# A change to a kernel

A Trainium2 kernel in raw Bass. Each change is traced through the code before it is run; then its result is given, and at the end why.

## The inputs

From the reference program:

~~~python
D_MODEL = 1024
BATCH = 1
SEQ = 256
DEPTH = 2
GRID_W = 64
CTX_LEN = 256
N_MIXERS = 3
N_HEADS = 16
N_KV_HEADS = 4
HEAD_DIM = D_MODEL // N_HEADS
Q_PER_KV = N_HEADS // N_KV_HEADS
QKV_DIM = (N_HEADS + 2 * N_KV_HEADS) * HEAD_DIM
ATTN_SCALE = HEAD_DIM ** -0.5
ROPE_THETA = 10000.0
BLOCK_Q = 128
WINDOW = 128
NA_WIN_H = 8
NA_WIN_W = 16
N_GROUPS = 4
EXPERTS_PER_GROUP = 8
N_EXPERTS = N_GROUPS * EXPERTS_PER_GROUP
TOP_K_IN_GROUP = 2
EXPERT_HIDDEN = D_MODEL // 2
MOE_BLOCK = 128
NORM_EPS = 1e-6
NEG_INF = -1e30
N_A_LAYERS = (DEPTH + N_MIXERS - 1) // N_MIXERS
N_B_LAYERS = (DEPTH + N_MIXERS - 2) // N_MIXERS
N_C_LAYERS = DEPTH // N_MIXERS
CHUNK = 64
BRANCH_W = 512
N_BRANCH = 3
EPS = 1e-6
SG_BLOCK = 128
SG_GROUPS = 4
SG_GROUP_W = BRANCH_W // SG_GROUPS
MLA_HEADS = 8
MLA_NOPE = 64
MLA_ROPE = 32
MLA_QK = MLA_NOPE + MLA_ROPE
MLA_V = 64
MLA_Q_RANK = 256
MLA_KV_RANK = 128
Q_BLOCK = 128
GLA_HEADS = 4
GLA_DK = 64
GLA_DV = 128
GLA_GATE_RANK = 16
GLA_TAU = 16.0
def setup_inputs(seed=0):
    out = dict(first_inputs(seed))
    for name, value in second_inputs(seed + 1).items():
        if name != "x":
            out[name + "_2"] = value
    return out
def setup_inputs(seed=0):
    import zlib
    import numpy as np
    out = dict(_drawn_inputs(seed))
    spreads = {}
    factors = {'g_attn': 5.827,
     'sink_a': 8.0,
     'gq_b': 8.0,
     'gk_b': 8.0,
     'b_group': 7.531,
     'b_router': 4.623,
     'sg_ln_g_2': 8.0,
     'sg_ln_b_2': 8.0,
     'sg_b_2': 8.0,
     'mla_cq_g_2': 8.0,
     'mla_ckv_g_2': 8.0,
     'mla_q_g_2': 8.0,
     'mla_k_g_2': 8.0,
     'gla_b_gate_2': 2.77,
     'gla_o_g_2': 6.323}
    for name, (base, spread) in spreads.items():
        noise = np.random.default_rng([zlib.crc32(name.encode()), seed]).standard_normal(out[name].shape)
        drawn = base * np.exp(spread * noise) if base else spread * noise
        out[name] = __import__('jax').numpy.asarray(drawn.astype(out[name].dtype))
    for name, factor in factors.items():
        out[name] = (out[name] * factor).astype(out[name].dtype)
    return out
~~~

## The kernel

This version passes the check below. Parts that the changes do not touch are left out, as marked.

~~~python
from contextlib import ExitStack
import concourse.bass as bass
from concourse import mybir
F32 = mybir.dt.float32
I32 = mybir.dt.int32
BF16 = mybir.dt.bfloat16
ALU = mybir.AluOpType
ACT = mybir.ActivationFunctionType
AX = mybir.AxisListType.X
P = 128
D = 1024
KD = D // P
NT = 4
LAT = 2
# ... lines 15 to 19 left out
EPS = 1e-6
# ... lines 21 to 32 left out
MH, MN, MR, MV = 8, 64, 32, 64
# ... lines 34 to 46 left out
C_GATE = C_ZC + GH * GV
BRANCHES = 3
# ... lines 49 to 67 left out
    def due(sem, n=1):
        taken[sem.name] = (taken[sem.name] if sem.name in taken else 0) + n
        return taken[sem.name]
    def one(sem):
        given[sem.name] = so_far(sem) + 1
        return 1
    def so_far(sem):
        return given[sem.name] if sem.name in given else 0
    return due, one, so_far
def build(nc, t, out):
    ctx = ExitStack()
    with ctx:
# ... lines 80 to 90 left out
        big = sb("big", [P, ACTV])
# ... lines 92 to 100 left out
        def cut(a, n, *dims, parts=P):
            v = big[0:parts, a:a + n]
            if len(dims) == 2:
                return v.rearrange("p (a b) -> p a b", a=dims[0])
            if len(dims) == 3:
                return v.rearrange("p (a b c) -> p a b c", a=dims[0], b=dims[1])
            return v
        def X(tile):
            return xl[:, tile, :] if tile < LAT else xc[:, tile - LAT, :]
# ... lines 110 to 150 left out
        R0 = 6144
# ... lines 152 to 174 left out
        HT2 = cut(0, 2048, KD, LAT * P)
        PROJ = cut(2048, 2 * C_GATE, LAT, C_GATE)
        R0 = 2048 + 2 * C_GATE
        LNG, LNB, CQG, CKVG = rt(BW), rt(BW), rt(QR), rt(KVR)
# ... lines 179 to 184 stand in the diff
        WUQ, WUKV = rt(2 * MH * MQK, 2, MH * MQK), rt(MH * (MN + MV))
        KVR_ = rt(2 * MH * (MN + MV), LAT, MH * (MN + MV))
        QK, SQ = rt(2 * MH * MQK, 2 * MH, MQK), rt(2 * MH * MQK, 2 * MH, MQK)
        assert R0 <= ACTV
# ... lines 189 to 194 left out
        R0 = WORK
# ... lines 196 to 201 left out
        assert R0 <= ACTV
        YT = [rt(4 * LAT * P, 4, LAT * P) for _ in range(2)]
        assert R0 <= ACTV
        R0 = WORK + BRANCHES * D
# ... lines 206 to 209 left out
        after = (LAT + 1) * BRANCHES * D
        T1 = spare[:, after:after + 2048].rearrange("p (k n) -> p k n", k=4)
        S12 = cut(2048 + 2 * C_GATE, 1024, 2, 512)
        S34 = spare[:, after + 2048:after + 3072].rearrange("p (s n) -> p s n", s=2)
# ... lines 214 to 219 stand in the diff
        def col(n):
            nonlocal s0
            s0 += n
            return small[:, s0 - n:s0]
        ss, rstd = col(8), col(8)
# ... lines 225 to 236 left out
        MT = [[col(16).rearrange("p (k s) -> p k s", k=KD) for _ in range(2)] for _ in range(2)]
        gT = col(40).rearrange("p (l k) -> p l k", l=5)
        gain = col(16).rearrange("p (l k) -> p l k", l=2)
        rtot, rden = col(2), col(2)
        eps2 = col(1)
# ... lines 242 to 245 left out
        BANK_F = (banks[2], banks[7], banks[6])
        w_in = [sem(f"weights_slot{i}") for i in range(SLOTS + 2)]
        s_unitA, s_unitD = sem("unit_for_scalar"), sem("unit_for_vector")
        s_outA, s_outD = sem("unit_taken_by_scalar"), sem("unit_taken_by_vector")
# ... lines 250 to 252 left out
        s_sum, s_root = sem("mean_squares_ready"), sem("roots_ready")
# ... lines 254 to 264 left out
        s_ss = sem("norm_sum")
# ... lines 266 to 299 left out
        s_v = sem("vector_chain")
        s_a = sem("scalar_chain")
        s_p2 = sem("second_vectors_loaded")
        s_rtot = sem("inverse_root_of_rows")
        s_bg = sem("gate_bias_loaded")
        s_fin, s_finA, s_finD = sem("beside_unit_ready"), sem("beside_unit_taken_by_scalar"), sem("beside_unit_taken_by_vector")
        s_mix, s_paired, s_gate = sem("mixed_weights_ready"), sem("paired_rows_scaled"), sem("gate_rows_ready")
        s_sig, s_sgd, s_mask = sem("gates_opened"), sem("spatial_rows_gated"), sem("mask_rows_loaded")
        s_dp, s_da = sem("vector_result_for_tensor"), sem("vector_result_for_scalar")
        s_ad = sem("scalar_result_for_vector")
# ... lines 310 to 325 left out
        for layer in range(2):
# ... lines 327 to 339 left out
            moe_at.append(len(stream))
# ... lines 341 to 345 left out
        LAST_IN = (C_GATE - 6 * 512) // 2
        IN_CHUNKS = [(c * 512, 512) for c in range(6)] + [(6 * 512 + i * LAST_IN, LAST_IN) for i in range(2)]
        IN_ORDER = (0, 1, 3, 2, 4, 5, 6, 7)
        HALF = KD // 2
# ... lines 350 to 362 stand in the diff
        STEPS = [(m, k) for m in range(len(BESIDE)) for k in range(BESIDE[m][3])]
        ENDS = [sum(b[3] for b in BESIDE[:m + 1]) for m in range(len(BESIDE))]
        BY_SCALAR = [b[0] in ("unit", "a11b11") for b in BESIDE]
        SCALAR_PER = sum(BY_SCALAR)
        VECTOR_PER = len(BESIDE) - SCALAR_PER
        F_BANK, F_BEHIND = [], []
        for m in range(2 * len(BESIDE)):
# ... lines 370 to 376 stand in the diff
            elif g == IN_PAIRS and name == "s1t1":
                F_BANK.append(2)
            else:
                F_BANK.append(F_BANK[into[0]] if into else 1 - F_BANK[-1] if m else 0)
            held = [i for i in range(m) if F_BANK[i] == F_BANK[m]]
            F_BEHIND.append(held[-1] if held else None)
        def beside_taken(n):
            layer, m = n // len(BESIDE), n % len(BESIDE)
            if BY_SCALAR[m]:
                return s_finA, layer * SCALAR_PER + sum(BY_SCALAR[:m + 1])
            return s_finD, layer * VECTOR_PER + m + 1 - sum(BY_SCALAR[:m + 1])
        def beside_index(layer, name, g):
            return layer * len(BESIDE) + [b[0:2] for b in BESIDE].index((name, g))
        def ended(a, b):
# ... lines 391 to 398 stand in the diff
                    kind, c = PAIRED[g][1 if name == "s3t3" else 0]
                    RELEASED.append((kind, layer, c))
        for layer in range(2):
            for c, n in [IN_CHUNKS[i] for i in IN_ORDER]:
# ... lines 403 to 455 left out
        def fill_items():
            items = [(q, k) for q in (1, 2, 3) for k in range(KD)]
# ... lines 458 to 466 left out
        marks = {}
        def quarters(layer, g):
            x, y, cols = PAIRED[g]
            vx, vy = (slot_view(slot_of[at[kind, layer, c]])[:, 0:KD * cols].rearrange("p (k n) -> p k n", k=KD)
                      for kind, c in (x, y))
            return vx[:, 0:4, :], vy[:, 0:4, :], vx[:, 4:8, :], vy[:, 4:8, :], cols
        def pair_rows(g):
            cols = PAIRED[g][2]
            if PAIRED[g][0][0] == "in":
                a = PAIRED[g][0][1]
                return [[PROJ[:, tile, a + c * cols:a + (c + 1) * cols] for c in range(2)] for tile in range(LAT)]
            a = PAIRED[g][0][1] * 512
# ... lines 479 to 485 stand in the diff
        def _(pe):
            due, one, so_far = counters()
            count = {"A": 0, "D": 0}
            o_units = [0]
            rings = {"A": (BANK_A, s_unitA, s_outA), "D": (BANK_D, s_unitD, s_outD)}
            def unit(which):
                bk, _, out_s = rings[which]
                n = count[which]
                count[which] += 1
                if n >= len(bk):
                    pe.wait_ge(out_s, n - len(bk) + 1)
                return bk[n % len(bk)] if "second" not in marks or which == "D" else bank_a(n)
            def taken(which):
                if count[which]:
                    pe.wait_ge(rings[which][2], count[which])
# ... lines 501 to 519 left out
            nc.tensor.transpose(unit("A")[:, 0:7 * KD], CROWS, ident[0:7 * KD, 0:7 * KD]).then_inc(s_unitA, 1)
# ... lines 521 to 879 left out
                    ins = nc.tensor.matmul(banks[6][:, 128:128 + 32 * n], C("before"), MS[:, a:b, :].rearrange("p t e -> p (t e)"),
                                           start=False, stop=True, skip_group_check=True)
# ... lines 882 to 917 left out
            def beside(layer, steps):
                for _ in range(steps):
                    m, k = STEPS[made[0] % len(STEPS)]
                    n = layer * len(BESIDE) + m
                    made[0] += 1
                    name, g, tile, ks = BESIDE[m]
                    u = BANK_F[F_BANK[n]]
                    if k == 0 and F_BEHIND[n] is not None:
                        pe.wait_ge(*beside_taken(F_BEHIND[n]))
                    if name == "unit":
                        c, cols = IN_CHUNKS[g]
                        w, at_ = weights(("in", layer, c))
                        ins = nc.tensor.matmul(u[:, 0:cols], HT2[:, k, tile * P:(tile + 1) * P],
                                               w[:, 0:KD * cols].rearrange("p (k n) -> p k n", k=KD)[:, k, :],
                                               start=(k == 0), stop=(k == ks - 1))
                        last_use[at_] = (s_fin, n + 1)
                    else:
                        x, y = (at[kind, layer, c] for kind, c in PAIRED[g][0:2])
                        b11, b12, b21, b22, cols = quarters(layer, g)
                        if k == 0 and name in ("a11b11", "a12b21"):
                            pe.wait_ge(w_in[slot_of[x]], 16 * arrival[x])
                        if k == 0 and name == "s4b22":
# ... lines 940 to 954 stand in the diff
                            last_use[y] = (s_fin, beside_index(layer, "s3t3", g) + 1)
                    if k == ks - 1:
                        ins.then_inc(s_fin, 1)
            def in_unit(layer, i, tile):
                c0, n = IN_CHUNKS[i]
                w, at_ = weights(("in", layer, c0))
                w = w[:, 0:KD * n].rearrange("p (k n) -> p k n", k=KD)
                u = unit("A")
                for k in range(KD):
                    ins = nc.tensor.matmul(u[:, 0:n], HT2[:, k, tile * P:(tile + 1) * P], w[:, k, :],
                                           start=(k == 0), stop=(k == KD - 1))
                ins.then_inc(s_unitA, 1)
                release(at_, "A")
                marks["in", layer, i, tile] = count["A"]
            def spatial(tile):
                pe.wait_ge(s_dp, due(s_dp))
# ... lines 971 to 975 left out
            def latents_turn(tile):
                pe.wait_ge(s_dp, due(s_dp))
# ... lines 978 to 990 left out
            def heads_turn():
                pe.wait_ge(s_dp, due(s_dp))
# ... lines 993 to 1006 left out
            def branch(layer, n, turned_at):
                pe.wait_ge(s_outA, turned_at)
# ... lines 1009 to 1021 left out
            rows_at = {}
            def rows_turn(layer, tile):
                pe.wait_ge(s_xr, 3 * NT + LAT + (tile + 1 if layer == 0 else 2 * LAT + tile + 1))
                turn_rows(X(tile), "AD")
                rows_at[tile] = count["A"], count["D"]
            def rows_turned(tile):
                pe.wait_ge(s_outA, rows_at[tile][0])
                pe.wait_ge(s_outD, rows_at[tile][1])
            last_block(1, (0,))
            last_block(1, (1,), (0,))
            rows_turn(0, 0)
# ... lines 1033 to 1045 stand in the diff
                    ins = nc.tensor.transpose(u[:, g * P:(g + 1) * P], SGW[:, g, :], ident)
                ins.then_inc(s_unitD, 1)
                for tile in range(LAT):
                    in_unit(layer, 3, tile)
                spatial(0)
                in_unit(layer, 2, 0)
                spatial(1)
                turned_at = latents_turn(0)
                in_unit(layer, 2, 1)
                pe.wait_ge(s_outA, turned_at)
# ... lines 1056 to 1059 left out
                pe.wait_ge(s_outA, turned_at)
# ... lines 1061 to 1065 left out
                for tile in range(LAT):
                    units = {}
                    n = P * (tile + 1)
                    for s in range(MH + 2):
# ... lines 1070 to 1073 left out
                        if 1 <= s <= MH:
                            h = s - 1
                            pe.wait_ge(s_outA, units[h])
# ... lines 1077 to 1095 left out
                            beside(layer, POINTS["heads"][tile])
# ... lines 1097 to 1176 left out
        def _(act):
            due, one, so_far = counters()
            count = {"A": 0}
# ... lines 1180 to 1197 left out
            def modulated_to_ht(layer, tiles):
                shift, scale = MT[layer]
                for tile in tiles:
                    u = take()
                    for k in range(4):
                        s = tile // LAT
                        ins = nc.scalar.activation(HT[:, k, tile * P:(tile + 1) * P], u[:, k * P:(k + 1) * P], ACT.Identity,
                                                   scale=scale[:, k, s:s + 1], bias=shift[:, k, s:s + 1])
# ... lines 1206 to 1211 left out
            for layer in range(2):
# ... lines 1213 to 1247 left out
                def probabilities(u):
# ... lines 1249 to 1253 left out
                    for r in range(2):
                        pr = PR[u % 3][:, r, :]
                        for i in range(2 if hh is None else 1):
                            n = 256 if hh is None else 512
                            h = 4 * g + 2 * (i if hh is None else hh) + r
                            ins = nc.scalar.activation(pr[:, i * n:(i + 1) * n], sc[r][:, i * n:(i + 1) * n], ACT.Exp,
                                                       bias=nm[:, h:h + 1], accum_out=rs[:, h:h + 1])
# ... lines 1261 to 1339 left out
            def ht2_out(tile, scale=None):
# ... lines 1341 to 1346 left out
                ins.then_inc(s_outA, 1)
            def sum_and_root(tile):
                act.wait_ge(s_xr, due(s_xr))
                nc.scalar.activation(junk[:, :], X(tile), ACT.Square, accum_out=ss[:, tile:tile + 1]).then_inc(s_a, one(s_a))
                act.wait_ge(s_a, so_far(s_a))
                nc.scalar.activation(rden[:, tile:tile + 1], ss[:, tile:tile + 1], ACT.Sqrt, scale=1.0 / D, bias=eps).then_inc(s_ss, 1)
            def weighted_sum(tile):
                act.wait_ge(s_xr, due(s_xr))
                nc.scalar.activation(junk[:, :], KVR_[:, tile, :], ACT.Square, accum_out=ss[:, 2 + tile:3 + tile]).then_inc(s_a, one(s_a))
                act.wait_ge(s_a, so_far(s_a))
                act.sem_inc(s_ss, 1)
            steps = [0]
            def beside(layer, n):
                first, steps[0] = steps[0], steps[0] + n
                for i in ended(first, steps[0]):
                    name, g, tile, _ = BESIDE[i % len(BESIDE)]
                    if name == "unit":
                        c, cols = IN_CHUNKS[g]
                        act.wait_ge(s_fin, i + 1)
                        nc.scalar.activation(PROJ[:, tile, c:c + cols], BANK_F[F_BANK[i]][:, 0:cols], ACT.Copy,
                                             scale=rtot[:, tile:tile + 1]).then_inc(s_finA, 1)
                    if name == "a11b11":
                        cols = PAIRED[g][2]
                        act.wait_ge(s_fin, i + 1)
                        nc.scalar.activation(ZS[:, 0, :] if g == IN_PAIRS else pair_rows(g)[1][0], BANK_F[F_BANK[i]][:, 0:cols], ACT.Copy).then_inc(s_finA, 1)
                    if name == "a12b21" and g == 1:
                        act.wait_ge(*beside_taken(beside_index(layer, "a22t4", 0)))
                        for tile in range(LAT):
                            v = PROJ[:, tile, IN_CHUNKS[6][0]:C_GATE]
                            nc.scalar.activation(v, v, ACT.Copy, scale=rtot[:, tile:tile + 1]).then_inc(s_paired, 1)
            def in_out(i, tile):
                c0, n = IN_CHUNKS[i]
                u = take()
                copy_out(PROJ[:, tile, c0:c0 + n], u[:, 0:n], rtot[:, tile:tile + 1])
# ... lines 1381 to 1390 left out
                    v = GS[tile][:, n * D:(n + 1) * D]
                    nc.scalar.activation(v, v, ACT.Sigmoid).then_inc(s_sig, 1)
            def branch_out(n):
                for tile in range(LAT):
# ... lines 1395 to 1418 stand in the diff
                in_out(3, 1)
                roots(hrs[:, 0:2])
                in_out(2, 0)
                roots(hrs[:, 0:2])
                latents_out(0)
                in_out(2, 1)
                act.wait_ge(s_outA, count["A"])
# ... lines 1426 to 1428 left out
                beside(layer, POINTS["rows"][0])
                roots(hrs[:, 0:2 * MH])
                beside(layer, POINTS["rows"][1])
                act.wait_ge(*beside_taken(beside_index(layer, "unit", 4) + 1))
                silu_rows(C_ZB)
                for tile in range(LAT):
                    n = P * (tile + 1)
                    for h in range(MH):
                        u = take()
                        act.wait_ge(s_max, due(s_max))
                        nc.scalar.activation(PR2[:, h % 2, 0:n], u[:, 0:n], ACT.Exp, bias=nm[:, h:h + 1], scale=MQK ** -0.5,
                                             accum_out=rs[:, h:h + 1]).then_inc(s_outA, 1)
                        beside(layer, POINTS["heads"][tile])
                act.wait_ge(s_paired, LAT * (layer + 1))
                silu_rows(C_ZC)
                for tile in range(LAT):
# ... lines 1445 to 1448 left out
                    nc.scalar.activation(LX[:, 0:256], LX[:, 0:256], ACT.Exp, scale=-1.0).then_inc(s_a, one(s_a))
                    act.wait_ge(s_a, so_far(s_a))
                    nc.scalar.activation(LX[:, 0:256], LX[:, 0:256], ACT.Ln, bias=1.0).then_inc(s_ad, 1)
# ... lines 1452 to 1456 left out
                    nc.scalar.activation(dec[0:GK, :], dec[0:GK, :], ACT.Exp).then_inc(s_ad, 1)
# ... lines 1458 to 1461 left out
                    beside(layer, POINTS["states"][tile])
# ... lines 1463 to 1468 left out
                open_gates(layer, 2)
                branch_out(2)
                for tile in range(LAT):
                    ht2_out(tile)
# ... lines 1473 to 1480 stand in the diff
            V = nc.vector
            count = {"D": 0}
            def take():
                count["D"] += 1
                dve.wait_ge(s_unitD, count["D"])
                return BANK_D[(count["D"] - 1) % len(BANK_D)]
            mark_at = [0]
            def mark():
                mark_at[0] = (mark_at[0] + 1) % 8
                return marks_col[:, mark_at[0]:mark_at[0] + 1]
            def note(sem):
                dve.wait_ge(s_outD, so_far(s_outD))
                V.memset(mark(), 0.0).then_inc(sem, one(sem))
            def bc(v, *shape):
                return v.to_broadcast(list(shape))
            def inverse_root(dst):
                dve.wait_ge(s_root, due(s_root))
                V.reciprocal(dst, dst).then_inc(s_v, one(s_v))
                dve.wait_ge(s_v, so_far(s_v))
            def ada_columns(layer):
                shift, scale = MT[layer]
# ... lines 1502 to 1508 left out
            def filled(q):
                dve.wait_ge(s_adak, marks["ada", q])
# ... lines 1511 to 1513 left out
                V.memset(mark(), 0.0).then_inc(s_ada, one(s_ada))
# ... lines 1515 to 1521 left out
            def x_there(tiles, s_there):
                dve.wait_ge(s_there, 16)
                for tile in tiles:
                    V.memset(ss[:, tile:tile + 1], 0.0).then_inc(s_xr, one(s_xr))
# ... lines 1526 to 1534 left out
            def normalized(tile):
                dve.wait_ge(s_ss, due(s_ss))
                V.reciprocal(rstd[:, tile:tile + 1], ss[:, tile:tile + 1]).then_inc(s_v, one(s_v))
# ... lines 1538 to 1540 left out
            def modulated_half(layer, tile):
                shift, scale = MT[layer]
# ... lines 1543 to 1896 left out
                    V.tensor_copy(mask16[:, 0, :], C("before"))
# ... lines 1898 to 2038 left out
            def ht2_out(tile, scale=None):
# ... lines 2040 to 2043 left out
                else:
                    V.tensor_tensor(dst, src, bc(scale[:, 4:8].unsqueeze(2), P, 4, P), ALU.mult).then_inc(s_outD, one(s_outD))
            def weighted(tile):
                V.tensor_tensor(KVR_[:, tile, :], X(tile), GF, ALU.mult).then_inc(s_xr, one(s_xr))
                dve.wait_ge(s_xr, so_far(s_xr))
            def inverse(dst, src):
                dve.wait_ge(s_ss, due(s_ss))
                V.reciprocal(dst, src).then_inc(s_v, one(s_v))
                dve.wait_ge(s_v, so_far(s_v))
            V.tensor_tensor(gain[:, 0, :], gT[:, 2, :], gT[:, 3, :], ALU.mult)
            V.tensor_copy(gain[:, 1, :], gT[:, 4, :]).then_inc(s_v, one(s_v))
# ... lines 2055 to 2072 stand in the diff
                V.tensor_reduce(dst, SQF[:, 1024:1024 + n], AX, ALU.add).then_inc(s_v, one(s_v))
                dve.wait_ge(s_v, so_far(s_v))
            steps = [0]
            def beside(layer, n):
                first, steps[0] = steps[0], steps[0] + n
                for i in ended(first, steps[0]):
                    name, g, _, _ = BESIDE[i % len(BESIDE)]
                    if name in ("unit", "a11b11"):
                        continue
                    if g == IN_PAIRS:
                        dve.wait_ge(s_fin, i + 1)
                        out_rows(layer, name, BANK_F[F_BANK[i]])
# ... lines 2085 to 2090 stand in the diff
                        dve.wait_ge(*beside_taken(beside_index(layer, "a11b11", g)))
                        V.tensor_tensor(z11, u, z21, ALU.add).then_inc(s_finD, 1)
                        mixed_weights(layer, g, 2)
                    if name == "s1t1":
                        V.tensor_tensor(z22, u, z21, ALU.add).then_inc(s_finD, 1)
                        mixed_weights(layer, g, 3)
                    if name == "s2t2":
                        V.tensor_tensor(z12, u, z21, ALU.add).then_inc(s_finD, 1)
                        mixed_weights(layer, g, 4)
                    if name == "s4b22":
                        dve.wait_ge(*beside_taken(beside_index(layer, "s2t2", g)))
                        V.tensor_tensor(z12, u, z12, ALU.add).then_inc(s_finD, 1)
                        gate_rows(layer, g - 1, 0)
                    if name == "s3t3":
                        V.tensor_tensor(z22, u, z22, ALU.add).then_inc(s_finD, 1)
                        gate_rows(layer, g - 1, 1)
                    if name == "a22t4":
                        V.tensor_tensor(z21, u, z21, ALU.add).then_inc(s_finD, 1)
                        mixed_weights(layer, g + 1, 1)
                        if g + 1 == IN_PAIRS:
                            for tile in range(LAT):
                                gate_rows(layer, g, tile)
            def out_rows(layer, name, u):
# ... lines 2114 to 2117 left out
                if name == "s2t2":
                    dve.wait_ge(*beside_taken(beside_index(layer, "a11b11", IN_PAIRS)))
                    V.tensor_tensor(ZS[:, 1, :], u, ZS[:, 0, :], ALU.add).then_inc(s_finD, 1)
                if name == "s1t1":
                    V.tensor_tensor(ZS[:, 2, :], u, ZS[:, 0, :], ALU.add).then_inc(s_finD, 1)
                    dve.wait_ge(*beside_taken(beside_index(layer, "s1t1", IN_PAIRS)))
                    done(V.tensor_tensor(x0, x0, ZS[:, 0:2, :], ALU.add))
                if name == "a12b21":
                    V.tensor_tensor(x0[:, 0, :], u, x0[:, 0, :], ALU.add).then_inc(s_finD, 1)
                    done(V.tensor_tensor(x1, x1, ZS[:, 0:3:2, :], ALU.add))
                if name == "s4b22":
                    V.tensor_tensor(x0[:, 1, :], u, x0[:, 1, :], ALU.add).then_inc(s_finD, 1)
                    V.memset(mark(), 0.0).then_inc(s_xr, one(s_xr))
                if name == "s3t3":
                    V.tensor_tensor(x1[:, 1, :], u, x1[:, 1, :], ALU.add)
                    V.tensor_tensor(x1[:, 0, :], u, x1[:, 0, :], ALU.add).then_inc(s_finD, 1)
                    dve.wait_ge(*beside_taken(beside_index(layer, "s3t3", IN_PAIRS)))
                if name == "a22t4":
                    V.tensor_tensor(x1[:, 0, :], u, x1[:, 0, :], ALU.add).then_inc(s_finD, 1)
                    dve.wait_ge(*beside_taken(beside_index(layer, "a22t4", IN_PAIRS)))
                    V.memset(mark(), 0.0).then_inc(s_xr, one(s_xr))
            def out_weights(layer, which):
                b11, b12, b21, b22, cols = quarters(layer, IN_PAIRS)
                if which == 1:
                    dve.wait_ge(s_unitA, marks["branched", layer])
# ... lines 2143 to 2145 left out
                else:
                    dve.wait_ge(s_mix, so_far(s_mix))
                dst, a, b = ((T1, b12, b11), (T2, b22, T1), (T3, b22, b12), (T4, b21, T2))[which - 1]
                V.tensor_tensor(dst, a, b, ALU.subtract).then_inc(s_mix, one(s_mix))
            def merged_rows(layer):
                dve.wait_ge(s_outA, marks["merged_turned", layer])
                V.tensor_tensor(S1, A21, A22, ALU.add).then_inc(s_v, one(s_v))
                dve.wait_ge(s_v, so_far(s_v))
                V.tensor_tensor(S2, S1, A11, ALU.subtract).then_inc(s_dp, one(s_dp))
                V.tensor_tensor(S3, A11, A21, ALU.subtract)
                dve.wait_ge(s_dp, so_far(s_dp))
                V.tensor_tensor(S4, A12, S2, ALU.subtract).then_inc(s_dp, one(s_dp))
            def gate_rows(layer, g, tile):
                if g < 1:
                    return
                dve.wait_ge(*beside_taken(beside_index(layer, "a22t4", g)))
                v = GS[tile][:, (g - 1) * D:g * D]
                V.scalar_tensor_tensor(v, v, rtot[:, tile:tile + 1], BG[:, (g - 1) * D:g * D], ALU.mult, ALU.add).then_inc(s_gate, 1)
            def mixed_weights(layer, g, which):
                if g == IN_PAIRS:
                    return
                b11, b12, b21, b22, cols = quarters(layer, g)
                t1 = T1[:, :, 0:cols]
                if which == 1:
                    for kind, c in PAIRED[g][0:2]:
                        n = at[kind, layer, c]
                        dve.wait_ge(w_in[slot_of[n]], 16 * arrival[n])
                    V.tensor_tensor(t1, b12, b11, ALU.subtract).then_inc(s_mix, one(s_mix))
                dve.wait_ge(s_mix, so_far(s_mix))
                if which == 2:
                    V.tensor_tensor(b11, b22, t1, ALU.subtract).then_inc(s_mix, one(s_mix))
                if which == 3:
                    V.tensor_tensor(b12, b22, b12, ALU.subtract).then_inc(s_mix, one(s_mix))
# ... lines 2179 to 2197 stand in the diff
                V.tensor_copy(SGT, u[:, :].rearrange("p (g n) -> p g n", g=SG_GROUPS)).then_inc(s_v, one(s_v))
                dve.wait_ge(s_v, so_far(s_v))
                V.memset(SGT[64:P, :, 0:64], 0.0).then_inc(s_outD, one(s_outD))
                dve.wait_ge(s_outD, so_far(s_outD))
                for tile in range(LAT):
                    dve.wait_ge(s_ad, due(s_ad))
# ... lines 2204 to 2208 left out
                    V.tensor_scalar(v, v, hss[:, 0:1], None, ALU.subtract).then_inc(s_v, one(s_v))
                    dve.wait_ge(s_v, so_far(s_v))
                    square_sum(hss[:, 1:2], v, BW)
                    V.tensor_scalar(hrs[:, 0:1], hss[:, 1:2], 1.0 / BW, EPS, ALU.mult, ALU.add).then_inc(s_sum, one(s_sum))
# ... lines 2213 to 2215 left out
                    V.tensor_tensor(v, v, LNB, ALU.add).then_inc(s_dp, one(s_dp))
                    dve.wait_ge(s_dp, so_far(s_dp))
                for tile in range(LAT):
                    dve.wait_ge(s_outA, marks["in", layer, 3, tile])
# ... lines 2220 to 2222 left out
                    V.tensor_scalar(hrs[:, 0:1], hss[:, 0:1], 1.0 / QR, EPS, ALU.mult, ALU.add).then_inc(s_v, one(s_v))
                    dve.wait_ge(s_v, so_far(s_v))
                    V.tensor_scalar(hrs[:, 1:2], hss[:, 1:2], 1.0 / KVR, EPS, ALU.mult, ALU.add).then_inc(s_sum, one(s_sum))
# ... lines 2226 to 2228 left out
                    V.scalar_tensor_tensor(ckv, ckv, hrs[:, 1:2], CKVG, ALU.mult, ALU.mult).then_inc(s_dp, one(s_dp))
                    dve.wait_ge(s_dp, so_far(s_dp))
# ... lines 2231 to 2237 left out
                for tile in range(LAT):
# ... lines 2239 to 2242 left out
                    for c in range(2):
                        u = take()
                        V.tensor_copy(KVR_[:, tile, c * 512:(c + 1) * 512], u[:, :]).then_inc(s_outD, one(s_outD))
# ... lines 2246 to 2252 left out
                    V.tensor_copy(QK[:, MH:2 * MH, 0:MN],
                                       KVR_[:, tile, :].rearrange("p (h d) -> p h d", h=MH)[:, :, 0:MN]).then_inc(s_v, one(s_v))
# ... lines 2255 to 2304 left out
                            beside(layer, POINTS["heads"][tile])
# ... lines 2306 to 2321 left out
                for tile in range(LAT):
# ... lines 2323 to 2372 left out
                    V.memset(mark(), 0.0).then_inc(s_dp, one(s_dp))
# ... lines 2374 to 2383 left out
                    V.tensor_scalar(hrs[:, 0:GH], hss[:, 0:GH], 1.0 / GV, EPS, ALU.mult, ALU.add).then_inc(s_sum, one(s_sum))
# ... lines 2385 to 2392 left out
                V.memset(mark(), 0.0).then_inc(s_dp, one(s_dp))
# ... lines 2394 to 2410 left out
                V.memset(mark(), 0.0).then_inc(s_dp, one(s_dp))
# ... lines 2412 to 2414 left out
                merged_rows(layer)
                out_weights(layer, 3)
                out_weights(layer, 4)
                beside(layer, 6 * HALF)
# ... lines 2419 to 2428 stand in the diff
            G = nc.gpsimd
            def load_vector(dst, row, s, n=16):
                pool.dma_start(dst, row.partition_broadcast(dst.shape[0])).then_inc(s, n)
            def mod(layer, s, which):
# ... lines 2433 to 2697 left out
~~~

## The check

Each version is built for the chip and then run in the instruction-level simulator with its race detector on. The run must end, and the outputs must be finite and agree with the reference within bounds. A version can fail by a data race, a semaphore race, a deadlock, NaN or inf, wrong values, a read of memory that it has not written, or a refusal by the build. The simulator fills memory that was never written with NaN and refuses most reads of bytes that still belong to an earlier tile. The race detector takes semaphore waits and drains, with what follows from them, as order. Queue order serves between TensorE's matmuls and transposes, except in the row-tile case below; on another engine it does not order a compute instruction's write after an earlier compute instruction's read, whatever the distance. It also counts as data races, when nothing orders them, two engines on one PSUM bank and 32-partition quadrant, reads included; two matmuls from different row tiles of one tiling mode into one bank and quadrant; and two Pool instructions in which different Q7 cores both read or both write the same 16 partitions, the cores being counted from each operand's start partition. A wait on an engine's compute instruction covers its earlier compute instructions. Most reads of SBUF or PSUM bytes last written under another tensor's name are refused, padding included.

## Change 1, to the kernel above

~~~diff
--- before.py
+++ after.py
@@ -179,6 +179,7 @@
         GMLA, OG = rt(2 * MQK, 2, MQK), rt(GV)
         WGU, BGU, SGB = rt(256)[0:GR], rt(256)[0:1], rt(4)
         CT = rt(3 * P, 3, P)
+        PR2T2 = cut(R0, 1024, 2, 512)
         PR2, PT2 = rt(512, 2, 256), rt(512, 2, 256)
         TMP = PR2.rearrange("p a b -> p (a b)")
         WORK = R0
@@ -214,6 +215,8 @@
         S1, S2, S3, S4 = (v.rearrange("p (k n) -> p k n", k=4) for v in (S12[:, 0, :], S12[:, 1, :], S34[:, 0, :], S34[:, 1, :]))
         T2, T3, T4 = (cut(2048 + 2048 * i, 2048, 4, 512) for i in range(3))
         ZS = cut(WORK, 3 * 512, 3, 512)
+        F12 = PR2T2
+        SF1, SF2 = (F12[:, i, :].rearrange("p (k n) -> p k n", k=4) for i in range(2))
         A11, A12 = HT2[:, 0:4, 0:P], HT2[:, 4:8, 0:P]
         A21, A22 = HT2[:, 0:4, P:2 * P], HT2[:, 4:8, P:2 * P]
         s0 = 0
@@ -350,13 +353,16 @@
         PAIRED = [(("in", IN_CHUNKS[6][0]), ("in", IN_CHUNKS[7][0]), LAST_IN)]
         PAIRED += [(("gate", 2 * n), ("gate", 2 * n + 1), 512) for n in range(BRANCHES)]
         IN_PAIRS = len(PAIRED)
-        BESIDE = [("unit", i, tile, KD) for i in (4, 5) for tile in range(LAT)] + [("a11b11", 0, None, HALF)]
+        FIRST = IN_PAIRS + 1
+        BESIDE = [(name, FIRST, None, HALF) for name in ("a11b11", "a12b21", "s1t1", "s2t2", "s4b22", "s3t3", "a22t4")]
+        BESIDE += [("unit", i, tile, KD) for i in (4, 5) for tile in range(LAT)] + [("a11b11", 0, None, HALF)]
         for g in range(len(PAIRED)):
             BESIDE += [(name, g, None, HALF) for name in ("a12b21", "s1t1", "s2t2", "s4b22", "s3t3")]
             if g + 1 < IN_PAIRS:
                 BESIDE.append(("a11b11", g + 1, None, HALF))
             BESIDE.append(("a22t4", g, None, HALF))
         PAIRED.append((("out2", 0), ("out2", 1), 512))
+        PAIRED.append((("in", IN_CHUNKS[0][0]), ("in", IN_CHUNKS[1][0]), 512))
         BESIDE += [(name, IN_PAIRS, None, HALF) for name in ("a11b11", "s2t2", "s1t1", "a12b21", "s4b22", "s3t3", "a22t4")]
         ADDS_TO = {"s4b22": "s1t1", "s3t3": "s2t2", "a22t4": "s3t3"}
         T_NUMBER = {"s1t1": 1, "s2t2": 2, "s3t3": 3, "a22t4": 4}
@@ -370,7 +376,9 @@
             name, g = BESIDE[m % len(BESIDE)][0:2]
             into = [i for i in range(m) if name in ADDS_TO and i // len(BESIDE) == m // len(BESIDE)
                     and BESIDE[i % len(BESIDE)][0:2] == (ADDS_TO[name], g)]
-            if g == IN_PAIRS and name == "a22t4":
+            if g == FIRST and name in ("a12b21", "s1t1", "s2t2", "a22t4"):
+                F_BANK.append(2 if name == "s1t1" else 1 - F_BANK[m - 1] if name == "a12b21" else F_BANK[m - (3 if name == "s2t2" else 5)])
+            elif g == IN_PAIRS and name == "a22t4":
                 F_BANK.append(F_BANK[m - 3])
             elif g == IN_PAIRS and name == "a12b21":
                 F_BANK.append(F_BANK[m - 3])
@@ -391,8 +399,9 @@
             return [layer * len(BESIDE) + m for layer in range(2) for m in range(len(BESIDE)) if a < layer * len(STEPS) + ENDS[m] <= b]
         RELEASED = []
         for layer in range(2):
-            RELEASED += [("in", layer, IN_CHUNKS[i][0]) for i in IN_ORDER[:6]]
             for name, g, _, _ in BESIDE:
+                if name == "unit" and ("in", layer, IN_CHUNKS[3][0]) not in RELEASED:
+                    RELEASED += [("in", layer, IN_CHUNKS[i][0]) for i in (3, 2, 4, 5)]
                 if name == "a11b11" and g == IN_PAIRS:
                     RELEASED += [("branch", layer, b) for b in range(BRANCHES)]
                 if name in ("s3t3", "a22t4"):
@@ -479,7 +488,7 @@
             return [[GS[tile][:, a + c * 512:a + (c + 1) * 512] for c in range(2)] for tile in range(LAT)]
         POINTS = {"rows": (18, 20), "heads": (4, 3), "decay": (3, 6), "logs": (7, 7), "exps": (7, 6),
                   "turned": (3, 3), "states": (4, 4)}
-        assert sum(sum(v) * (MH if name == "heads" else 1) for name, v in POINTS.items()) == ENDS[-8]
+        assert sum(sum(v) * (MH if name == "heads" else 1) for name, v in POINTS.items()) == len(STEPS) - 2 * 7 * HALF
         def bank_a(n):
             return BANK_A[n % 3] if n < marks["second"] else BANK_A[(n - marks["second"]) % 2]
         @block.tensor
@@ -940,15 +949,18 @@
                             pe.wait_ge(w_in[slot_of[y]], 16 * arrival[y])
                         if k == 0 and g == IN_PAIRS and name in ("s2t2", "s4b22"):
                             pe.wait_ge(s_dp, due(s_dp))
+                        if k == 0 and g == FIRST and name == "s1t1":
+                            pe.wait_ge(s_dp, due(s_dp))
                         if k == 0 and name in T_NUMBER:
-                            pe.wait_ge(s_mix, 4 * (len(PAIRED) * layer + g) + T_NUMBER[name])
+                            pe.wait_ge(s_mix, 4 * (len(PAIRED) * layer + (g + 1) % len(PAIRED)) + T_NUMBER[name])
                         if g == IN_PAIRS:
                             t2, t3, t4 = T2, T3, T4
                         else:
                             t2, t3, t4 = b11, b12, b21
-                        a, b = {"a11b11": (A11, b11), "a12b21": (A12, b21), "s1t1": (S1, T1[:, :, 0:cols]), "s2t2": (S2, t2),
+                        s1, s2 = (SF1, SF2) if g == FIRST else (S1, S2)
+                        a, b = {"a11b11": (A11, b11), "a12b21": (A12, b21), "s1t1": (s1, T1[:, :, 0:cols]), "s2t2": (s2, t2),
                                 "s4b22": (S4, b22), "s3t3": (S3, t3), "a22t4": (A22, t4)}[name]
-                        ins = nc.tensor.matmul(u[:, 0:cols], a[:, k, :], b[:, k, :], start=(k == 0 and (name not in ADDS_TO or (g == IN_PAIRS and name == "a22t4"))),
+                        ins = nc.tensor.matmul(u[:, 0:cols], a[:, k, :], b[:, k, :], start=(k == 0 and (name not in ADDS_TO or (g in (IN_PAIRS, FIRST) and name == "a22t4"))),
                                                stop=(k == ks - 1), skip_group_check=True)
                         last_use[x] = last_use[y] = (s_fin, n + 1)
                         if name == "a22t4":
@@ -1033,13 +1045,12 @@
             last_block(1, (1,), (1,))
             for layer in range(2):
                 rows_turned(0)
-                in_unit(layer, 0, 0)
+                beside(layer, HALF)
                 rows_turn(layer, 1)
-                in_unit(layer, 1, 0)
+                marks["rows_turned", layer] = rows_at[1]
+                beside(layer, HALF)
                 rows_turned(1)
-                marks["rows_turned", layer] = rows_at[1]
-                in_unit(layer, 0, 1)
-                in_unit(layer, 1, 1)
+                beside(layer, 5 * HALF)
                 pe.wait_ge(s_dp, due(s_dp))
                 u = unit("D")
                 for g in range(SG_GROUPS):
@@ -1395,24 +1406,24 @@
                     u = take()
                     copy_out(YT[n % 2][:, :, tile * P:(tile + 1) * P], u[:, :].rearrange("p (k n) -> p k n", k=4))
             ht2_out(0, gain[:, 0, :])
-            for tile in range(LAT):
-                sum_and_root(tile)
-            for tile in range(LAT):
-                weighted_sum(tile)
-            act.wait_ge(s_sum, due(s_sum))
-            nc.scalar.activation(rtot, rtot, ACT.Sqrt, scale=1.0 / D, bias=eps2).then_inc(s_root, 1)
             for layer in range(2):
-                act.wait_ge(s_rtot, LAT * layer + 1)
-                in_out(0, 0)
                 ht2_out(1, gain[:, layer, :])
+                beside(layer, 7 * HALF)
+                if layer == 0:
+                    for tile in range(LAT):
+                        sum_and_root(tile)
+                    for tile in range(LAT):
+                        weighted_sum(tile)
+                    act.wait_ge(s_sum, due(s_sum))
+                    nc.scalar.activation(rtot, rtot, ACT.Sqrt, scale=1.0 / D, bias=eps2).then_inc(s_root, 1)
+                else:
+                    for tile in range(LAT):
+                        sum_and_root(tile)
                 act.wait_ge(s_rtot, LAT * layer + LAT)
-                in_out(1, 0)
-                in_out(0, 1)
-                in_out(1, 1)
-                act.wait_ge(s_outA, count["A"])
+                act.wait_ge(*beside_taken(beside_index(layer, "a22t4", FIRST)))
                 for tile in range(LAT):
                     v = PROJ[:, tile, C_U:C_U + 2 * BW]
-                    nc.scalar.activation(v, v, ACT.Gelu_apprx_tanh).then_inc(s_ad, 1)
+                    nc.scalar.activation(v, v, ACT.Gelu_apprx_tanh, scale=rtot[:, tile:tile + 1]).then_inc(s_ad, 1)
                 roots(hrs[:, 0:1])
                 in_out(3, 0)
                 roots(hrs[:, 0:1])
@@ -1473,8 +1484,6 @@
                 beside(layer, 7 * HALF)
                 if layer == 0:
                     ht2_out(0, gain[:, 1, :])
-                    for tile in range(LAT):
-                        sum_and_root(tile)
         @block.vector
         def _(dve):
             due, one, so_far = counters()
@@ -2055,18 +2064,6 @@
             dve.wait_ge(s_v, so_far(s_v))
             combine(0)
             combine(1, lambda: ht2_out(0, gain[:, 0, :]))
-            weighted(0)
-            weighted(1)
-            for tile in range(LAT):
-                inverse(rstd[:, tile:tile + 1], rden[:, tile:tile + 1])
-            for tile in range(LAT):
-                dve.wait_ge(s_ss, due(s_ss))
-            V.scalar_tensor_tensor(rtot, ss[:, 0:LAT], EPS, ss[:, LAT:2 * LAT], ALU.mult, ALU.add).then_inc(s_sum, one(s_sum))
-            dve.wait_ge(s_root, due(s_root))
-            V.reciprocal(rtot, rtot).then_inc(s_rtot, one(s_rtot))
-            dve.wait_ge(s_rtot, so_far(s_rtot))
-            V.memset(mark(), 0.0).then_inc(s_rtot, one(s_rtot))
-            V.tensor_scalar(X(0), KVR_[:, 0, :], rstd[:, 0:1], None, ALU.mult).then_inc(s_v, one(s_v))
             def square_sum(dst, v, n):
                 V.tensor_tensor(SQF[:, 1024:1024 + n], v, v, ALU.mult).then_inc(s_v, one(s_v))
                 dve.wait_ge(s_v, so_far(s_v))
@@ -2085,6 +2082,18 @@
                         continue
                     cols = PAIRED[g][2]
                     (z11, z12), (z21, z22) = pair_rows(g)
+                    if g == FIRST and name in ("s4b22", "s3t3", "a22t4"):
+                        u = BANK_F[F_BANK[i]]
+                        dve.wait_ge(s_fin, i + 1)
+                        dve.wait_ge(*beside_taken(i - 1))
+                        if name == "s4b22":
+                            V.tensor_tensor(z12, u, z12, ALU.add).then_inc(s_finD, 1)
+                        if name == "s3t3":
+                            V.tensor_tensor(z22, u, z22, ALU.add)
+                            V.tensor_tensor(z21, u, z21, ALU.add).then_inc(s_finD, 1)
+                        if name == "a22t4":
+                            V.tensor_tensor(z21, u, z21, ALU.add).then_inc(s_finD, 1)
+                        continue
                     u = BANK_F[F_BANK[i]][:, 0:cols]
                     dve.wait_ge(s_fin, i + 1)
                     if name == "a12b21":
@@ -2179,19 +2188,47 @@
                 if which == 4:
                     V.tensor_tensor(b21, b21, b11, ALU.subtract).then_inc(s_mix, one(s_mix))
             def mixed_rows(layer):
+                V.tensor_tensor(S1, A21, A22, ALU.add).then_inc(s_v, one(s_v))
+                dve.wait_ge(s_v, so_far(s_v))
+                V.tensor_tensor(S2, S1, A11, ALU.subtract).then_inc(s_v, one(s_v))
+            def first_rows(layer):
+                dve.wait_ge(s_outD, so_far(s_outD))
                 dve.wait_ge(s_outA, marks["rows_turned", layer][0])
-                V.tensor_tensor(S1, A21, A22, ALU.add).then_inc(s_v, one(s_v))
-                dve.wait_ge(s_v, so_far(s_v))
-                V.tensor_tensor(S2, S1, A11, ALU.subtract).then_inc(s_v, one(s_v))
+                V.tensor_tensor(SF1, A21, A22, ALU.add).then_inc(s_v, one(s_v))
+                dve.wait_ge(s_v, so_far(s_v))
+                V.tensor_tensor(SF2, SF1, A11, ALU.subtract).then_inc(s_dp, one(s_dp))
                 V.tensor_tensor(S3, A11, A21, ALU.subtract)
-                dve.wait_ge(s_v, so_far(s_v))
-                V.tensor_tensor(S4, A12, S2, ALU.subtract).then_inc(s_v, one(s_v))
+                dve.wait_ge(s_dp, so_far(s_dp))
+                V.tensor_tensor(S4, A12, SF2, ALU.subtract).then_inc(s_v, one(s_v))
             for layer in range(2):
+                mixed_weights(layer, FIRST, 1)
                 ht2_out(1, gain[:, layer, :])
+                first_rows(layer)
+                beside(layer, 2 * HALF)
                 if layer == 0:
-                    dve.wait_ge(s_outD, so_far(s_outD))
-                    V.tensor_scalar(X(1), KVR_[:, 1, :], rstd[:, 1:2], None, ALU.mult).then_inc(s_v, one(s_v))
-                    dve.wait_ge(s_v, so_far(s_v))
+                    weighted(0)
+                beside(layer, HALF)
+                if layer == 0:
+                    weighted(1)
+                    for tile in range(LAT):
+                        inverse(rstd[:, tile:tile + 1], rden[:, tile:tile + 1])
+                beside(layer, 2 * HALF)
+                if layer == 0:
+                    for tile in range(LAT):
+                        dve.wait_ge(s_ss, due(s_ss))
+                    V.scalar_tensor_tensor(rtot, ss[:, 0:LAT], EPS, ss[:, LAT:2 * LAT], ALU.mult, ALU.add).then_inc(s_sum, one(s_sum))
+                    for tile in range(LAT):
+                        V.tensor_scalar(X(tile), KVR_[:, tile, :], rstd[:, tile:tile + 1], None, ALU.mult).then_inc(s_v, one(s_v))
+                    dve.wait_ge(s_root, due(s_root))
+                    V.reciprocal(rtot, rtot).then_inc(s_rtot, one(s_rtot))
+                    dve.wait_ge(s_rtot, so_far(s_rtot))
+                    V.memset(mark(), 0.0).then_inc(s_rtot, one(s_rtot))
+                    dve.wait_ge(s_v, so_far(s_v))
+                else:
+                    for tile in range(LAT):
+                        inverse(rtot[:, tile:tile + 1], rden[:, tile:tile + 1])
+                        V.memset(mark(), 0.0).then_inc(s_rtot, one(s_rtot))
+                beside(layer, 2 * HALF)
                 dve.wait_ge(s_p2, due(s_p2, 16 * N_P2))
                 V.memset(mark(), 0.0).then_inc(s_dp, one(s_dp))
                 u = take()
@@ -2419,10 +2456,6 @@
                 if layer == 0:
                     ht2_out(0, gain[:, 1, :])
                 beside(layer, HALF)
-                if layer == 0:
-                    for tile in range(LAT):
-                        inverse(rtot[:, tile:tile + 1], rden[:, tile:tile + 1])
-                        V.memset(mark(), 0.0).then_inc(s_rtot, one(s_rtot))
         @block.gpsimd
         def _(pool):
             due, one, so_far = counters()
~~~

### Trace

1. The diff in order.
 - `PR2T2`: a view of the 1024 columns that PR2 and PT2 then take. `F12`, `SF1`, `SF2` are names on it.
 - `FIRST` = 5, with seven new products at the head of BESIDE. PAIRED gains ("in",0),("in",512).
 - F_BANK gets a FIRST case. RELEASED is now derived from BESIDE.
 - The POINTS assertion is reworded.
 - PE: a new `s_dp` wait, `s_mix` renumbered, s1/s2 chosen by g, start on FIRST's a22t4, and four `in_unit` calls become `beside` of 1+1+5 halves.
 - ACT: four `in_out` calls are dropped, the sums move into the layer, and Gelu takes `scale=rtot`.
 - DVE: FIRST handlers, `first_rows`, a shorter `mixed_rows`, and the rtot work is moved.

2. Counts. IN_PAIRS = 4, so BESIDE has 7+4+1+27+7 = 46 entries, 10 by scalar and 36 by vector. Steps are 28+32+4+108+28 = 200. POINTS gives 38+56+9+14+13+6+8 = 144 = 200-56, so the assertion holds. ACT consumes 28+144+28. DVE's new calls take 2+1+2+2 = 7 halves, also 28. PE's take 1+1+5.

3. Banks, layer 0. a11b11 is index 0; a12b21 1-0 = 1; s1t1 2; s2t2 F_BANK[0] = 0; s4b22 joins s1t1 in 2; s3t3 joins s2t2 in 0; a22t4 takes F_BANK[1] = 1. The next unit gets 1-1 = 0. Layer 1 starts at m=46 with 1-F_BANK[45], in {0,1}, because the IN_PAIRS a22t4 copies an index of 0 or 1.
 F_BEHIND: s2t2 waits for a11b11's s_finA, s4b22 for s1t1's s_finD, s3t3 for s2t2, a22t4 for a12b21. Each of these four PE writes therefore follows the reader of its bank.

4. Algebra. Does the new bank use still give the product? P1 is copied to z21. DVE makes z11 = P2+P1, z22 = P5+P1, z12 = P6+P1. Then z12 += P5+P3 from index 2, z22 += P6+P7, z21 += P6+P7, and a22t4 with start=True leaves only its own product, added to z21. T4 is b21-T2, whose sign suits an addition. All four quadrants are right. s4b22 and s3t3 have start False, and nothing with start touches their banks between, so the bits are still set.

5. `s_mix`. Each layer makes 4 for FIRST, 16 for g=0..3 and 4 for IN_PAIRS, 24 in all. PE waits 4*(6*layer+(g+1)%6)+T: FIRST maps to 0, g=0 to 1, g=4 to 5. In-place T2 into b11 follows `dve.wait_ge(s_fin, i + 1)` for a12b21, after a11b11's read. T4 into b21 follows s2t2. `continue` keeps FIRST out of `gate_rows` and `mixed_weights(g+1,1)`.

6. `s_dp`. DVE's SF2 increments it, then the `s_p2` marker. PE takes one at s1t1, then one before SGW. The order matches. Is S4 visible to s4b22? That product waits on s1t1's s_finD, issued by DVE after S4, and a wait on an engine's compute instruction covers its earlier compute ones. S3 is covered likewise.

7. HT2 reads. a11b11 and a12b21 read tile 0, after `rows_turned(0)`. S1 needs tile 1: `first_rows` waits `s_outD` so_far and `s_outA` at marks["rows_turned"][0], assigned by the tensor block, whose code runs earlier. Products with A22 follow `rows_turned(1)`.

8. ACT units. PE drops four A units and ACT drops four `take`s, so the ring stays aligned. Removed waits: `s_rtot` LAT*layer+1 and `s_outA` count. The new wait `beside_taken(a22t4, FIRST)` is s_finD 36*layer+6, and six vector handlers each increment once. With `s_rtot` at 2 or 4 it covers PROJ and rtot before Gelu. Scaling moves from the copy into Gelu's affine input, which is func(scale*in+bias), and a [P,1] scale is legal.

9. Same-engine order on DVE. s4b22, s3t3 and a22t4 each wait `beside_taken(i - 1)`: 3, 4, 5, all vector ones. z22 and z12 were written before those points; z21's readers are covered before it is rewritten. a12b21 waits for ACT's copy of z21. Closed.

10. The moved norm. `s_xr`: combine ends at 16, weighted gives 17 and 18, out_rows 19 and 20. ACT takes 15,16 then 17,18, and 19,20 in layer 1. `s_ss`: 1,2 to inverse and 3,4 to the bare waits; layer 1 uses 5,6. `s_rtot` reaches 2, then 4. X(1) is overwritten after PE's transpose, shown by `first_rows`' waits, and after ACT's square, shown by s_ss. Is there a cycle? ACT needs weighted(0) and weighted(1); DVE issues both before its first s_ss wait. PE's later products need a11b11's copy, which ACT makes before the sums. No cycle.

11. SF1/SF2 share PR2/PT2. Layer 0's PT2 readers on PE precede the A units whose s_outA DVE waits for. ACT's next Exp into PR2 comes after the FIRST a22t4 wait, hence after PE's reads. All go through tensor `big`, so no foreign name is read. `S12` lies on LNG/LNB, so FIRST's separate F12 leaves those rows alone.

12. PROJ overlaps T2..T4 (2048 to 8192). Layer 1's copy into PROJ waits s_fin 47, behind PE's last a22t4 read of T4. T1 in `spare` is rewritten in layer 1 after DVE saw the old s1t1 finish.

13. Releases. c1 goes at s3t3, c0 at a22t4, then 3,2,4,5, matching PE's order. DVE's last read of y is at T3, before PE's s3t3; of x at T4, before a22t4.

14. Open places. a11b11 of layer 0 writes banks[2] with F_BEHIND None, earlier than any beside step did; PE's `last_block` and the A ring's banks are left out. a12b21 and s1t1 come after `rows_turn(0, 1)`, which waits s_xr >= 16, the end of combine(1), so those are better covered. The memory of GF, now read after PROJ's first writes, and the gates of Pool's loads are left out too. `mixed_rows`' call is unseen; its S2 is signalled by s_v alone, but any later DVE increment that PE waits for covers it.

15. Accuracy. U and V now carry Winograd differences of weights and rows before Gelu and the layer norm. The same scheme already serves the gate chunks and the last input chunks, with more rounding but no large growth.

16. Weighing. No printed line yields a fault. The riskiest new access is a11b11's write into banks[2] at layer 0, whose older readers are unseen. Next is the in-place reuse of index 0 by s2t2, closed by `pe.wait_ge(*beside_taken(F_BEHIND[n]))`. The forecast is a pass, with a data race in unseen bank use as the main alternative.

Verdict before the run: it passes the check (chance of passing: 70 in 100).

### Result

The version passed the check. It also gave the right result on a Trainium2 chip.

## Why change 1 passed

A near version failed with a data race:

~~~text
RaceCondition: Single-core race (core 0)
READ(big) without proper synchronization with prior op WRITE(big) which is DVE instruction #1341, but this READ is only synchronized with DVE instructions through #1340.
Prior Instruction I-11205 : DVE TensorTensor wait:S[beside_unit_ready]>=4 out=[dt.float32@big_set+2560:[[22016, 128], [1, 512]]] in=[dt.float32@bank_set+1024:[[4096, 128], [1, 512]], dt.float32@big_set+6064:[[22016, 128], [1, 512]]] op=AluOpType.add  update:S[beside_unit_taken_by_vector]++1
[cut]
~~~

From that version to this one:

~~~diff
--- before.py
+++ after.py
@@ -2086,5 +2086,5 @@
                         u = BANK_F[F_BANK[i]]
                         dve.wait_ge(s_fin, i + 1)
-                        dve.wait_ge(*beside_taken(i - 2))
+                        dve.wait_ge(*beside_taken(i - 1))
                         if name == "s4b22":
                             V.tensor_tensor(z12, u, z12, ALU.add).then_inc(s_finD, 1)
@@ -2093,5 +2093,4 @@
                             V.tensor_tensor(z21, u, z21, ALU.add).then_inc(s_finD, 1)
                         if name == "a22t4":
-                            dve.wait_ge(*beside_taken(i - 1))
                             V.tensor_tensor(z21, u, z21, ALU.add).then_inc(s_finD, 1)
                         continue
~~~

In this change, FIRST's corner rows are built in place in PROJ. The easiest break is `z12`: `s2t2` (index 3) writes it with `V.tensor_tensor(z12, u, z21, ALU.add)`, and the next handler, `s4b22` (index 4), reads it back. `dve.wait_ge(*beside_taken(i - 1))` asks for index 3's `s_finD` and so keeps this right.

The near version waited `beside_taken(i - 2)`, which is index 2, `s1t1`. Its message fits. The prior op waits `beside_unit_ready` >= 4, so index 3 of layer 0. It reads bank_set+1024, which is `banks[2]` (F_BANK 0), and writes big+2560, which is 2048+512, `z12`. It also reads +6064, which is 2048+4016, `z21`. The message does not print the reader; it is likely `s4b22`'s read of `z12`. Order through #1340 likely comes from the `inverse` waits before `s2t2`, so the wait on `s1t1` added nothing.

The rule comes from the message: a DVE read of bytes that DVE wrote needs a wait covering that write or an explicit drain between them. The Trainium skill's VectorE page agrees that the automatic DRAIN after every DVE op does not make a same-engine read-after-write safe. It also says that one intervening DVE op removes the stale read, and T4's subtract stands between the two here. The near version on a chip: not run.

Elsewhere, `F_BEHIND`, the `s_mix` numbering and `beside_taken` of FIRST's `a22t4` before Gelu hold.

The trace in hindsight. The forecast was right. Step 9 decided it: it places the three waits at indices 3, 4 and 5 and has `z12` written before them. It did not name `s2t2` to `s4b22` as the tight pair, and step 16 ranked bank reuse as riskiest instead. The counts recomputed hold: 46 entries, 200 steps, `s_finD` 36*layer+6, `s_rtot` 2 and 4.

Step 10's `s_ss` numbers rest on left-out lines: `normalized` also takes `due(s_ss)`, so 1 to 6 can only be relative. Step 14 rested on left-out lines for `banks[2]`, GF, Pool's loads and `mixed_rows`' call, and step 15 on a guess. The check settles those doubts for the simulator. The right chip result supports the values there, without proving every access ordered.

To carry over. When a product's result is combined in place by successive VectorE handlers, find for each handler the index that last wrote the bytes it reads, and check that its wait reaches that index, not one earlier.
